# A change to a kernel

A Trainium2 kernel in raw Bass. Each change is traced through the code before it is run; then its result is given, and at the end why.

## The inputs

From the reference program:

~~~python
D_MODEL = 2048
BATCH = 1
SEQ = 256
DEPTH = 1
GRID_W = 64
CTX_LEN = 256
D_MIX = D_MODEL
GDN_HEADS = 8
GDN_DK = 128
GDN_DV = 128
GDN_W = GDN_HEADS * GDN_DV
FOURIER_W = D_MIX - GDN_W
FOURIER_GROUPS = 8
FOURIER_GC = FOURIER_W // FOURIER_GROUPS
CONV_K = 5
CHUNK = 64
D_FF = 5632
N_MOD = 9
RMS_EPS = 1e-6
L2_EPS = 1e-6
DT_MIN = 1e-3
DT_MAX = 1e-1
P_IN = 4 * GDN_W + 4 * GDN_HEADS + FOURIER_W
kernel_name = 'hybrid_gdn_fnet_macaron_prefix'
_drawn_inputs = setup_inputs
def setup_inputs(seed: int = 0) -> dict:
    key = jax.random.key(seed)
    ks = jax.random.split(key, 24)
    f32 = jnp.float32
    nrm = lambda kk, shape, fan: jax.random.normal(kk, shape, f32) * (fan ** -0.5)
    gain = lambda kk, shape: 1.0 + 0.02 * jax.random.normal(kk, shape, f32)
    dt = jnp.exp(jax.random.uniform(ks[14], (DEPTH, 2, GDN_HEADS), f32, math.log(DT_MIN), math.log(DT_MAX)))
    return {
        'x': jax.random.normal(ks[0], (BATCH, SEQ, D_MODEL), f32),
        'c': jax.random.normal(ks[1], (BATCH, D_MODEL), f32),
        'ctx': jax.random.normal(ks[2], (BATCH, CTX_LEN, D_MODEL), f32),
        'c_ctx': jax.random.normal(ks[3], (D_MODEL,), f32),
        'w_mod': 0.5 * nrm(ks[4], (DEPTH, D_MODEL, N_MOD * D_MODEL), D_MODEL),
        'b_mod': 0.02 * jax.random.normal(ks[5], (DEPTH, N_MOD * D_MODEL), f32),
        'g_pre': gain(ks[6], (DEPTH, 3, D_MODEL)),
        'g_post': gain(ks[7], (DEPTH, 3, D_MODEL)),
        'w1_gate': nrm(ks[8], (DEPTH, D_MODEL, D_FF), D_MODEL),
        'w1_up': nrm(ks[9], (DEPTH, D_MODEL, D_FF), D_MODEL),
        'w1_down': nrm(ks[10], (DEPTH, D_FF, D_MODEL), D_FF),
        'w_in': nrm(ks[11], (DEPTH, D_MODEL, P_IN), D_MODEL),
        'conv_w': nrm(ks[12], (DEPTH, CONV_K, 3 * GDN_W), CONV_K),
        'a_log': jnp.log(jax.random.uniform(ks[13], (DEPTH, 2, GDN_HEADS), f32, 1.0, 16.0)),
        'dt_bias': dt + jnp.log(-jnp.expm1(-dt)),
        'g_onorm': gain(ks[15], (DEPTH, GDN_DV)),
        'w_out': nrm(ks[16], (DEPTH, D_MIX, D_MODEL), D_MIX),
        'w2_gate': nrm(ks[17], (DEPTH, D_MODEL, D_FF), D_MODEL),
        'w2_up': nrm(ks[18], (DEPTH, D_MODEL, D_FF), D_MODEL),
        'w2_down': nrm(ks[19], (DEPTH, D_FF, D_MODEL), D_FF),
    }
def setup_inputs(seed=0):
    import zlib
    import numpy as np
    out = dict(_drawn_inputs(seed))
    spreads = {}
    factors = {'c_ctx': 3.379, 'g_pre': 5.954, 'g_post': 7.649, 'g_onorm': 8.0}
    for name, (base, spread) in spreads.items():
        noise = np.random.default_rng([zlib.crc32(name.encode()), seed]).standard_normal(out[name].shape)
        drawn = base * np.exp(spread * noise) if base else spread * noise
        out[name] = __import__('jax').numpy.asarray(drawn.astype(out[name].dtype))
    for name, factor in factors.items():
        out[name] = (out[name] * factor).astype(out[name].dtype)
    return out
~~~

## The kernel

This version passes the check below. Parts that the changes do not touch are left out, as marked.

~~~python
from contextlib import ExitStack
import numpy as np
import concourse.bass as bass
from concourse import mybir
F32 = mybir.dt.float32
F32R = mybir.dt.float32r
ALU = mybir.AluOpType
ACT = mybir.ActivationFunctionType
ds = bass.ds
P = 128
D = 2048
KT = D // P
CTX = 256
SEQ = 256
TOK = CTX + SEQ
DFF = 5632
HEADS = 8
GROUP = 512
ROUNDS = DFF // GROUP
GT = GROUP // P
# ... lines 21 to 31 left out
K_G, K_BETA, K_BG, K_GAMMA, K_KD, K_LASTF, K_LASTB, N_SC = 0, 1, 2, 3, 4, 5, 6, 7
# ... lines 33 to 35 left out
PAT_LAT = "wmm" * 8 + "w" * 4
PAT_B = "w" * 12
PAT_IN = "w" * 4
BOTH_ROWS = 3
LAT_ROWS = 4
# ... lines 41 to 44 left out
        self.iters, self.pattern = iters, pattern
        self.at = [n for n, c in enumerate(pattern) if c == "w"]
        self.mods = [n for n, c in enumerate(pattern) if c == "m"]
# ... lines 48 to 50 left out
S_A2 = Segment(S_A1, LAT_ROWS, PAT_LAT)
# ... lines 52 to 58 left out
S_F2L = Segment(S_F2, 1, PAT_B)
# ... lines 60 to 96 left out
def build_layer(nc, x, c, ctx, c_ctx, w_mod, b_mod, g_pre, g_post, w1_gate, w1_up, w1_down, w_in, conv_w,
                a_log, dt_bias, g_onorm, w_out, w2_gate, w2_up, w2_down, const1, const2, out):
    with ExitStack() as es:
        R_XN = 16512
        R_ACC = R_XN + 65536
        R_H = R_ACC + 32768
# ... lines 103 to 108 left out
        def sb(name, shape, offset, dt=F32):
            size = int(np.prod(shape[1:])) * 4
            assert offset % 32 == 0 and offset + size <= R_END, name
            return nc.alloc_sbuf_tensor_at(name, shape, dt, offset=offset)
# ... lines 113 to 122 left out
        xn = sb("xn", [P, 2, KT, TOK], R_XN, F32R)
        xn2 = sb("xn2", [P, 2, KT, SEQ], R_XN, F32R)
        x_in = sb("x_in", [P, 4, D], R_ACC)
        x_again = sb("x_again", [P, 4, D], R_XN)
        acc = sb("acc", [P, 4, D], R_ACC)
        y2 = sb("y2", [P, 2, D], R_ACC)
        h_parts = sb("h_parts", [P, 2, GT, TOK], R_H, F32R)
        h2_parts = sb("h2_parts", [P, 2, GT, SEQ], R_H, F32R)
        xt = sb("xt", [P, KT, TOK], R_XN + 4 * KT * TOK)
# ... lines 132 to 137 stand in the diff
        st_y, st_x = small("st_y", [P, 4, 4]), small("st_x", [P, 4, 2])
        sum_y, sum_x, ln_y, ln_x, r_y, r_x = (small(n, [P, 4]) for n in ("sum_y", "sum_x", "ln_y", "ln_x", "r_y", "r_x"))
        kv = sb("kv", [P, 2 * HEADS, TOK], R_ACC)
        qzf = sb("qzf", [P, 3 * HEADS, SEQ], R_TMP)
        silu_g = sb("silu_g", [P, 2, TOK], R_TMP)
        h_f32 = sb("h_f32", [P, 2, TOK], R_TMP + 4096)
        tmp = Bump(R_TMP, R_QZ)
        wk = tmp("wk", [P, 4, TOK])
# ... lines 146 to 157 left out
        post_g = cb("post_g", [P, 2, KT])
# ... lines 159 to 173 left out
        ident, ones = c1[:, 0:P], c1[:, P:2 * P]
# ... lines 175 to 211 left out
        xn_f = sb("xn_f", [P, KT, TOK], R_XN)
# ... lines 213 to 217 left out
        dft_t = c2[:, C_DFT + 2 * P:].rearrange("p (f t n) -> p f t n", f=2, t=2)
        HALVES = (slice(0, CHUNK), slice(CHUNK, P))
# ... lines 220 to 226 stand in the diff
            return a[:, n, :] if r == 0 else a[:, 2 * n:2 * n + 2, :]
        def slot_of(n, r):
# ... lines 229 to 233 left out
        def down_bank(tiles, jj, t):
# ... lines 235 to 239 left out
        WIDE_BANKS = (2, 6)
# ... lines 241 to 244 left out
        def both(m):
# ... lines 246 to 261 left out
        ps = es.enter_context(nc.psum_tensor("ps", [P, 8, 512], F32))
        def sem(name):
            return es.enter_context(nc.semaphore(name))
        vec_in, c1_in, x_re, c2_in, out_sem = sem("vec_in"), sem("c1_in"), sem("x_re"), sem("c2_in"), sem("out_sem")
        x_landed = [sem(f"x_landed{n}") for n in range(4)]
        raw_landed = [sem(f"raw_landed{n}") for n in range(RAW_SLOTS)]
        raw_free = [sem(f"raw_free{n}") for n in range(RAW_SLOTS)]
        hi_ready = sem("hi_ready")
        even_ready = sem("even_ready")
        units_done = sem("units_done")
        vecs_T, vecs_ok, c_ok, mod_T, mod_ok, mod_copied = (
            sem("vecs_T"), sem("vecs_ok"), sem("c_ok"), sem("mod_T"), sem("mod_ok"), sem("mod_copied"))
        cpad_zero = sem("cpad_zero")
        ssq_ok, ms_ok, root_ok, rb_ok, x_scaled, xT_ok, xT_used = (
# ... lines 276 to 282 stand in the diff
        in_copied = sem("in_copied")
        g_sum, u_sum = sem("g_sum"), sem("u_sum")
        def chunk_src(w, rows, r0, n_rows, col, n_cols):
            return w[0].rearrange("(k p) n -> p k n", p=P)[:, ds(r0, n_rows), ds(col, n_cols)]
        mod_half, scaled_ctx = sem("mod_half"), sem("scaled_ctx")
        xt_ok, pick_ok, mac_ctx, mod_mm = sem("xt_ok"), sem("pick_ok"), sem("mac_ctx"), sem("mod_mm")
        PER = {
# ... lines 290 to 299 left out
        hs = {k: sem(k) for k in PER}
        center_ok, conv_op, tile_ok, proj_copied, masks_in, const_ok, pz_ok = (
            sem("center_ok"), sem("conv_op"), sem("tile_ok"), sem("proj_copied"), sem("masks_in"), sem("const_ok"),
            sem("pz_ok"))
        early_in = sem("early_in")
        nsq_ok, nss_mm, nln_ok, nr_ok, norm_ok = sem("nsq_ok"), sem("nss_mm"), sem("nln_ok"), sem("nr_ok"), sem("norm_ok")
        out_ok = sem("out_ok")
        ab_sem = {k: sem(k) for k in ("ab_x", "ab_abs", "ab_e", "ab_ln", "ab_w", "ab_r0", "ab_rw", "ab_r", "ab_sp", "ab_m",
                                      "ab_me", "ab_g", "ab_b", "ab_ea", "abT", "abT_ok", "gcum", "gexp", "ab_bg")}
        class Head:
            def __init__(self, eng, h):
                self.eng, self.h = eng, h
            def wait(self, name, n=None):
                self.eng.wait_ge(hs[name], self.h * PER[name] + (PER[name] if n is None else n))
            def last(self, *names):
                self.ago(1, *names)
            def ago(self, back_by, *names):
                if self.h >= back_by:
                    for name in names:
                        self.eng.wait_ge(hs[name], (self.h - back_by + 1) * PER[name])
# ... lines 320 to 323 left out
        def _(sp):
            def load(seg, i, n, src):
# ... lines 326 to 330 left out
                dst = raw[:, slot, :].rearrange("p (k n) -> p k n", k=k)
# ... lines 332 to 386 left out
            sp.wait_ge(hs["vt_mm"], HEADS * PER["vt_mm"])
            sp.wait_ge(hs["s_ok"], HEADS * PER["s_ok"])
            sp.wait_ge(hs["p_ok"], HEADS * PER["p_ok"])
# ... lines 390 to 395 left out
            for n in range(4):
                t, c0 = n // 2, 1024 * (n % 2)
                sp.wait_ge(out_ok, n + 1)
                sp.dma_start(out[0, t * P:(t + 1) * P, c0:c0 + 1024], acc3[:, t, c0:c0 + 1024]).then_inc(out_sem, 16)
            sp.wait_ge(out_sem, 64)
        @block.gpsimd
        def _(pool):
            for n in range(RAW_SLOTS):
                pool.sem_inc(raw_free[n], 1)
            pool.sem_inc(units_done, PART_SLOTS)
            pool.sem_inc(h_ok, 1)
# ... lines 407 to 413 stand in the diff
            pool.wait_ge(mod_ok, 16)
            pool.dma_start(masks4[:].rearrange("p n c -> p (n c)"), const2[:, 0:N_FULL * P]).then_inc(masks_in, 16)
# ... lines 416 to 418 left out
            def strict_beta(a):
                a.last("n_ok")
                nc.gpsimd.tensor_tensor(strict_b[:], every(P_STRICT),
                                        sc_all[:, K_BETA, a.h, :].unsqueeze(2).to_broadcast([P, STEPS, CHUNK]),
                                        ALU.mult).then_inc(hs["sb_ok"], 1)
            pool.wait_ge(units_done, PART_SLOTS + 2 * S_OUT.weight)
            pool.wait_ge(early_in, 16)
# ... lines 426 to 433 stand in the diff
                nc.scalar.preload_act_table_set("natural_log_exp_and_others")
# ... lines 435 to 449 left out
        def mixer_act(act, split_first):
# ... lines 451 to 454 left out
            def transposed(a):
                a.wait("nT_mm")
                a.ago(2, "y_mm", "s_half")
                nc.scalar.activation(flat(n_T[:, a.h % 2]), ps[:, B_B, :], ACT.Copy).then_inc(hs["nT_ok"], 1)
# ... lines 459 to 474 left out
            def fnet_mid(m):
                m.wait("f_a")
                m.last("f_b")
                nc.scalar.activation(flat(f_mid[:]), ps[:, B_A, :], ACT.Copy).then_inc(hs["f_mid_ok"], 1)
# ... lines 479 to 504 left out
            def out_hi(b):
                b.wait("o_n2")
                nc.scalar.activation(flat(xn2[:, 0, b.h:b.h + 1, :]), o_out[:], ACT.Copy).then_inc(hs["o_hi"], 1)
            act.wait_ge(norm_ok, 2 * HEADS)
# ... lines 509 to 538 left out
        def _(act):
            def split_hi(seg, i, j, b):
# ... lines 541 to 545 left out
                if b == 0:
                    act.wait_ge(raw_landed[slot], 16 * (lap + 1) + 16 * (len(seg.pattern) // RAW_SLOTS) * i)
# ... lines 548 to 557 stand in the diff
                nc.scalar.activation(sq_junk[:, n % 4, :], src, ACT.Square, accum_out=column).then_inc(sq_ok, 1)
            def last_squares(r, N, G, a, j):
                tiles = N // P
                for t in range(tiles):
                    act.wait_ge(down_added, added(G, N) + (tiles * j + t if tiles == 4 else j) + 2)
                    square(SQ_Y[r] + tiles * j + t, a[:, t, 512 * j:512 * j + 512], st_y[:, t, j:j + 1])
            def ffn_round(seg, i, G, N, gpart, row=None, last=False, j0=0, sums=None, early=False):
                ubase = PART_SLOTS + 2 * (seg.weight + j0) + 2 * len(seg.at) * i
                for u in range(24):
                    if u in (8, 16):
                        s = u // 8 - 1
# ... lines 569 to 574 stand in the diff
                        s = u // 12
                        act.wait_ge(h_ok, 2 * G + s + 1)
                        if N == SEQ:
                            act.wait_ge(g_sum, 2 * (G - ROUNDS) + s + 1)
                            gate_in = silu_g[:, :, 0:N]
                        else:
                            act.wait_ge(units_done, ubase + u)
                            gate_in = ps[:, 4 * s:4 * s + 2, 0:N]
                        nc.scalar.activation(silu_g[:, :, 0:N], gate_in, ACT.Silu).then_inc(silu_ok, 1)
                        if sums is not None and s == 1:
                            nc.scalar.preload_act_table_set("natural_log_exp_and_others")
                    if row is not None and u == 20:
# ... lines 587 to 600 stand in the diff
            def first_copy(q, r):
                p = S_ST.pos + S_ST.mods[8 * q + 4 * r + 3]
# ... lines 603 to 605 left out
                nc.scalar.activation(mod_row_st[:, r, :], ps[:, 6 + r, :], ACT.Copy).then_inc(mod_copied, 1)
            def first_round():
# ... lines 608 to 611 left out
                for u in range(16):
                    if u in (4, 8):
                        s = u // 4 - 1
                        act.wait_ge(h_ok, s + 2)
                        nc.scalar.activation(h_parts[:, 0, 2 * s:2 * s + 2, :], h_f32[:], ACT.Copy).then_inc(h_hi, 1)
# ... lines 617 to 625 left out
            act.dma_start(vec_rows[:, V_BMOD:V_BMOD + N_MOD, :],
                          b_mod[0].rearrange("(v k p) -> k v p", p=P, k=KT)).then_inc(vec_in, 16)
# ... lines 628 to 707 left out
            def conv_silu(n):
                act.wait_ge(conv_op, conv_total(n))
                s0 = 2 * (n % 2)
                if n < KV_PAIRS:
                    dst, src = kv[:, 2 * n:2 * n + 2, :], cv[:, s0:s0 + 2, :]
                else:
                    t = 2 * (n - KV_PAIRS)
                    dst, src = qzf[:, t:t + 2, :], cv[:, s0:s0 + 2, 0:SEQ]
                nc.scalar.activation(dst, src, ACT.Silu).then_inc(tile_ok, 1)
            def evict(n, N):
                bank = pair_bank(n)
# ... lines 719 to 746 left out
            for n, (seg, i, pr) in enumerate(PROJ):
                N = TOK if n < KV_PAIRS else SEQ
                if n == KV_PAIRS:
                    act.wait_ge(xn_ok, 2 * KT)
# ... lines 751 to 770 left out
            def split_first():
                act.wait_ge(hs["p_ok"], HEADS * PER["p_ok"])
                act.wait_ge(hs["qg_ok"], HEADS)
                act.wait_ge(hs["vt_mm"], HEADS * PER["vt_mm"])
                for b in range(2):
                    unit = 2 * S_OUT.weight + b
                    act.wait_ge(raw_landed[S_OUT.pos % RAW_SLOTS], 16 * (S_OUT.pos // RAW_SLOTS + 1))
                    nc.scalar.activation(parts[:, unit % PART_SLOTS, 0, :],
                                         raw[:, S_OUT.pos % RAW_SLOTS, b * UNIT:(b + 1) * UNIT],
                                         ACT.Copy).then_inc(hi_ready, 1)
            mixer_act(act, split_first)
# ... lines 782 to 789 stand in the diff
            norms(1, 2, xn2, lambda b: split_hi(S_F2, 0, 1, b))
            ffn_round(S_F2, 0, ROUNDS, SEQ, h2_parts, early=True)
            with act.Fori(1, S_F2.iters) as i:
                ffn_round(S_F2, i, i + ROUNDS, SEQ, h2_parts)
            ffn_round(S_F2L, 0, 2 * ROUNDS - 1, SEQ, h2_parts, last=True, sums=(2, acc3))
            inv_root(6, 2, sum_y, ln_y, r_y)
        def gates_dve(dve, part):
# ... lines 797 to 808 left out
            if part == 3:
                dve.wait_ge(A["ab_r0"], 1)
                dve.wait_ge(A["ab_rw"], 1)
                nc.vector.tensor_tensor(ab_e, ab_e, ab_w, ALU.mult).then_inc(A["ab_r"], 1)
# ... lines 813 to 817 left out
            if part == 4:
                dve.wait_ge(A["ab_sp"], 1)
                dve.wait_ge(A["ab_ea"], 1)
                nc.vector.tensor_scalar(ab_x, ab_x, ealog[:, 0:1], -1.0, ALU.mult, ALU.mult).then_inc(A["ab_g"], 1)
                dve.wait_ge(A["ab_me"], 1)
                nc.vector.tensor_tensor(ab_e, ab_ln, ab_w, ALU.mult).then_inc(A["ab_b"], 1)
            if part == 5:
                dve.wait_ge(A["abT"], 1)
                for n in range(2):
                    tr = ps[:, 7, 256 * n:256 * n + 256].rearrange("p (s a h) -> p a h s", a=4, h=HEADS)
                    for half in range(2):
                        rows = slice(64 * half, 64 * half + 64)
# ... lines 830 to 837 left out
        def mixer_dve(dve, split_first):
# ... lines 839 to 915 left out
            def fnet_lo(m):
                m.wait("f_hi")
                row = flat(xn2[:, 0, m.h + HEADS:m.h + HEADS + 1, :]).bitcast(F32)
# ... lines 919 to 1044 left out
        def _(dve):
# ... lines 1046 to 1079 left out
            def first_round():
                ubase = PART_SLOTS + 2 * S_R0.weight
                for u in range(16):
                    if u in (4, 8):
# ... lines 1084 to 1086 left out
                        nc.vector.tensor_tensor(h_f32[:], silu_g[:], ps[:, 4 + 2 * s:6 + 2 * s, :], ALU.mult)\
                            .then_inc(h_ok, 1)
                        dve.wait_ge(h_hi, s + 1)
                        nc.vector.tensor_tensor(h_parts[:, 1, 2 * s:2 * s + 2, :], h_f32[:],
                                                h_parts[:, 0, 2 * s:2 * s + 2, :].bitcast(F32), ALU.subtract)\
                            .then_inc(h_split, 1)
                    split_lo(S_R0, 0, u // 2 + 1, u % 2)
                    if u >= 8 and u % 2:
                        j = (u - 9) // 2
                        for t in range(4):
                            if t < 3:
                                dve.wait_ge(down_tile, 3 * j + t + 1)
                            else:
# ... lines 1100 to 1110 stand in the diff
                        .then_inc(y_scaled, 1)
            def ffn_round(seg, i, G, N, gpart, a, row=None, last=False, j0=0, per=0, k0=0, rows=None, early=False):
                ubase = PART_SLOTS + 2 * (seg.weight + j0) + 2 * len(seg.at) * i
                for u in range(24):
                    if u in (4, 12) and N == SEQ:
                        s = u // 12
                        dve.wait_ge(units_done, ubase + u)
                        dve.wait_ge(h_ok, 2 * G + s + 1)
                        nc.vector.tensor_reduce(silu_g[:, :, 0:N], halves(4 * s), axis=mybir.AxisListType.X, op=ALU.add).then_inc(g_sum, 1)
                    if u in (8, 16):
# ... lines 1121 to 1123 left out
                        if N == SEQ:
                            nc.vector.tensor_reduce(h_f32[:, :, 0:N], halves(up), axis=mybir.AxisListType.X, op=ALU.add).then_inc(u_sum, 1)
                            dve.wait_ge(u_sum, 2 * (G - ROUNDS) + s + 1)
# ... lines 1127 to 1129 left out
                        dve.wait_ge(silu_ok, 2 * G + s + 1)
                        nc.vector.tensor_tensor(h_f32[:, :, 0:N], silu_g[:, :, 0:N], up_in, ALU.mult).then_inc(h_ok, 1)
                        dve.wait_ge(h_hi, 2 * G + s + 1)
# ... lines 1133 to 1135 left out
                    if u < 16 and u % 2 < per:
                        k = k0 + per * (u // 2) + u % 2
# ... lines 1138 to 1152 stand in the diff
                                    if e == 0:
                                        dve.wait_ge(down_tile, tiles_done(G, N) + j // 2 + 1)
                                    else:
                                        dve.wait_ge(units_done, ubase + u + 1)
                                    cols = slice(512 * (j - 1 + e), 512 * (j + e))
                                    bank = WIDE_BANKS[e]
                                    nc.vector.tensor_tensor(a[:, :, cols], a[:, :, cols], ps[:, bank:bank + 2, :],
                                                            ALU.add).then_inc(down_added, 1)
                            continue
                        for t in range(tiles):
                            if t < tiles - 1:
                                dve.wait_ge(down_tile, tiles_done(G, N) + (tiles - 1) * j + t + 1)
# ... lines 1165 to 1170 left out
            def first_place(q, r):
                dve.wait_ge(mod_T, 2 * q + r + 1)
                cols = slice(4 * q, 4 * q + 4)
# ... lines 1174 to 1181 left out
            def place_mod(row):
                dve.wait_ge(mod_T, row + 7)
# ... lines 1184 to 1200 left out
            nc.vector.tensor_copy(vecT[:].rearrange("p a b -> p (a b)"), ps[:, 6, 0:N_VEC * KT]).then_inc(vecs_ok, 1)
# ... lines 1202 to 1217 left out
            def coefs(r):
                for s in range(1 if r else 0, 2):
                    nc.vector.scalar_tensor_tensor(post_g[:, s, :], modT[:, 3 * r + 2, s, :], (0.5, 1.0, 0.5)[r],
                                                   vecT[:, V_GPOST + r, :], ALU.mult, ALU.mult).then_inc(coef_ok, 1)
                    if r < 2:
                        nc.vector.scalar_tensor_tensor(pre_a[:, s, :], modT[:, 3 * r + 4, s, :], 1.0,
                                                       vecT[:, V_GPRE + r + 1, :], ALU.add, ALU.mult).then_inc(coef_ok, 1)
            def v_of(k):
# ... lines 1226 to 1229 left out
                for s in range(2):
                    nc.vector.tensor_scalar(wk[:, k % 2, s * CTX:(s + 1) * CTX],
                                            xt[:, k, s * CTX:(s + 1) * CTX],
                                            pre_a[:, s, k:k + 1], modT[:, 0, s, k:k + 1],
                                            ALU.mult, ALU.add).then_inc(v_ok, 1)
# ... lines 1235 to 1254 left out
            with dve.Fori(0, S_A2.iters - 1) as i:
                ffn_round(S_A2, i, i + 7, TOK, h_parts, acc, i + 5, per=2)
            coefs(0)
            ffn_round(S_A2, S_A2.iters - 1, ROUNDS - 1, TOK, h_parts, acc, S_A2.iters + 4, per=2, rows=0)
# ... lines 1259 to 1261 left out
            def residual(r, num, a, resid, dst_rows, done):
                for n in range(2 * num):
                    t, cols = n // 2, slice(1024 * (n % 2), 1024 * (n % 2) + 1024)
# ... lines 1265 to 1273 stand in the diff
                residual(r, num, a, resid, rows_of(r), x_ok)
                next_units(0)
                total(st_x[:, 0:num, :], sum_x[:, 0:num], SQ_X[r] + 2 * num)
                dve.wait_ge(rb_ok, 3 + 2 * r)
                nc.vector.tensor_tensor(rdiag[:, 0:num, :], ident.unsqueeze(1).to_broadcast([P, num, P]),
                                        r_x[:, 0:num].unsqueeze(2).to_broadcast([P, num, P]), ALU.mult)\
# ... lines 1280 to 1285 left out
                for n in range(0, 4 * num, 2):
# ... lines 1287 to 1289 left out
                    for h in range(2):
                        k, s = half_of(r, n + 1, h)
                        nc.vector.tensor_scalar(wk[:, (n + 1) % 4, SEQ * h:SEQ * h + SEQ],
                                                ps[:, item_bank(n + 1), SEQ * h:SEQ * h + SEQ],
                                                pre_a[:, s, k:k + 1], modT[:, 3 * (r + 1), s, k:k + 1],
                                                ALU.mult, ALU.add).then_inc(v_dv, 1)
# ... lines 1296 to 1300 left out
            def conv(n, q):
# ... lines 1302 to 1306 left out
                for e in range(2):
                    bank, slot = pair_bank(n) + e, 2 * (n % 2) + e
# ... lines 1309 to 1311 left out
                    for span in range(0 if n < KV_PAIRS else 1, 2):
# ... lines 1313 to 1322 left out
                        nc.vector.scalar_tensor_tensor(o, s_, tap, o, ALU.mult, ALU.add).then_inc(conv_op, 1)
                        pos += 1
            def norm_scale(h):
# ... lines 1326 to 1328 left out
                nc.vector.tensor_tensor(k2, k2, r_k, ALU.mult).then_inc(norm_ok, 1)
                dve.wait_ge(nr_ok, 2 * h + 2)
                nc.vector.tensor_tensor(qzf[:, h, :], qzf[:, h, :], r_q, ALU.mult).then_inc(norm_ok, 1)
# ... lines 1332 to 1347 left out
            norm_scale(HEADS - 1)
            coefs(1)
            mixer_dve(dve, lambda: split_first(S_OUT))
            for q in range(4):
# ... lines 1352 to 1361 stand in the diff
            ffn_round(S_F2, 0, ROUNDS, SEQ, h2_parts, acc3, early=True)
            with dve.Fori(1, S_F2.iters) as i:
# ... lines 1364 to 1371 stand in the diff
            residual(2, 2, acc3, y2, [acc3[:, 0, :], acc3[:, 1, :]], out_ok)
        def gates_pe(pe, part):
# ... lines 1374 to 1394 left out
        def mixer_pe(pe):
            def mm(o, lhsT, rhs, start=True, stop=True):
                return nc.tensor.matmul(o, lhsT, rhs, start=start, stop=stop)
# ... lines 1398 to 1446 left out
            def gamma_rows(m, a):
# ... lines 1448 to 1450 left out
                for c_ in range(LSTEPS):
                    g1 = sc_all[:, K_G, m.h, 4 + c_:5 + c_].to_broadcast([P, P])
# ... lines 1453 to 1498 left out
            def solve_w(m):
# ... lines 1500 to 1502 left out
                for s in range(STEPS):
                    for half, c_ in enumerate((s, high_block(back(s)))):
                        rows = HALVES[half]
# ... lines 1506 to 1508 left out
            def solve_v(m, g):
# ... lines 1510 to 1512 left out
                for s in range(4 * g, 4 * g + 4):
                    for half, c_ in enumerate((s, high_block(back(s)))):
                        rows = HALVES[half]
# ... lines 1516 to 1631 left out
        def _(pe):
            def mm(o, lhsT, rhs, start, stop):
                return nc.tensor.matmul(o, lhsT, rhs, start=start, stop=stop)
# ... lines 1635 to 1697 left out
            def transpose_mod(row):
                pe.wait_ge(mod_copied, row + 7)
# ... lines 1700 to 1702 left out
            def down_unit(seg, i, j, jj, b, G, N, hp, first=False):
                slot = unit_ready(seg, i, j, b)
                tiles = N // P
                again = 1 if tiles == 4 else 2
                pe.wait_ge(h_split, 2 * G + b + 1)
                if jj == 0 and b == 0:
                    if first:
                        pe.wait_ge(h_ok, 2 * G + 3)
                    pe.wait_ge(silu_ok, 2 * G + 2)
                for t in range(tiles):
                    o = ps[:, down_bank(tiles, jj, t), :]
                    if jj >= again and b == 0:
                        pe.wait_ge(down_added, added(G, N) + tiles * (jj - again) + t + 2)
# ... lines 1716 to 1725 left out
            def wide_down(seg, i, j, jp, k, G, hp):
                slot = unit_ready(seg, i, j, k % 2)
                pe.wait_ge(h_split, 2 * G + k // 2 + 1)
                if jp == 0 and k == 0:
                    pe.wait_ge(silu_ok, 2 * G + 2)
                for e in range(2):
                    if jp and k == 0:
                        pe.wait_ge(down_added, added(G, SEQ) + e + 2)
                    for t in range(2):
                        o = ps[:, WIDE_BANKS[e] + t, :]
                        h_hi_, h_lo_ = hp[:, 0, k, P * t:P * t + P], hp[:, 1, k, P * t:P * t + P]
                        w_hi, w_lo = (parts[:, slot, x_, 512 * e:512 * e + 512] for x_ in range(2))
                        mm(o, h_hi_, w_hi, k == 0, False)
                        mm(o, h_hi_, w_lo, False, False)
                        last = mm(o, h_lo_, w_hi, False, k == GT - 1)
# ... lines 1741 to 1755 stand in the diff
                if turned[r] == 0:
                    pe.wait_ge(rdiag_ok, r + 1)
                for n in range(turned[r], upto):
                    if n >= 6:
                        m = n - 6
                        pe.wait_ge(v_dv if m % 2 else v_ok, (VD_AT if m % 2 else V_AT)[r] + 2 * (m // 2 + 1))
                    o = ps[:, item_bank(n), :]
                    for e in range(4):
                        k, t = (n, e) if r == 0 else (2 * n + e // 2, e % 2)
                        last = mm(o[:, P * e:P * e + P], src[t][:, P * k:P * k + P], rdiag[:, t, :], True, True)
                    last.then_inc(xT_ok, 1)
                turned[r] = max(turned[r], upto)
            def first_round():
                pe.wait_ge(mod_ok, 9)
                pe.wait_ge(mod_copied, 8)
                for j in range(4):
                    for b in range(2):
                        wide_unit(S_R0, 0, j, b, ((4, 5), (6, 7))[j // 2], TOK, xn)
# ... lines 1774 to 1780 stand in the diff
                    if j == 0:
                        pe.wait_ge(h_ok, 2 * G + 1)
                    if j == 2:
                        pe.wait_ge(down_added, added(G, N) + 1)
                    if j == 4 and mods is not None:
                        pe.wait_ge(mod_ok, mods)
                    if j == 6:
                        pe.wait_ge(silu_ok, 2 * G + 1)
# ... lines 1789 to 1795 stand in the diff
                    for b in range(2):
                        if N == SEQ:
# ... lines 1798 to 1808 stand in the diff
                        transpose_mod(row)
            pe.wait_ge(c1_in, 16)
            pe.wait_ge(vec_in, 16 * 9)
            for v in range(N_VEC):
                nc.tensor.transpose(ps[:, 6, v * KT:(v + 1) * KT], vec_rows[:, v, :], c1[0:KT, 0:KT])
            for t in range(TAPS):
                o = N_VEC * KT + 24 * t
# ... lines 1816 to 1843 left out
            with pe.Fori(0, S_A1.iters) as i:
                for half in range(2):
                    ffn_round(S_A1, i, 2 * i + 1 + half, TOK, xn, h_parts, i + 9, i + 2 if half else None,
# ... lines 1847 to 1855 stand in the diff
                pe.wait_ge(nsq_ok, 2 * h + 1)
                mm(ps[:, 6, :], ones, spare(h % 2), True, True).then_inc(nss_mm, 1)
                pe.wait_ge(nsq_ok, 2 * h + 2)
                mm(ps[:, 7, 0:SEQ], ones, spare(2)[:, h % 2, :], True, True).then_inc(nss_mm, 1)
            lat = xn[:, :, :, CTX:TOK]
            for n, (seg, i, pr) in enumerate(PROJ):
                N, a = (TOK, xn) if n < KV_PAIRS else (SEQ, lat)
# ... lines 1863 to 1865 left out
                elif was >= CONV_PAIRS:
                    pe.wait_ge(proj_copied, was - CONV_PAIRS + 1)
# ... lines 1868 to 1874 stand in the diff
                        gates_pe(pe, 0)
                    if (n, uu) == (11, 0):
                        gates_pe(pe, 1)
                    v = 4 * (n - Z_PAIRS) + uu
# ... lines 1879 to 1890 left out
            pe.wait_ge(hs["o_lo"], HEADS)
            pe.wait_ge(hs["f_lo"], HEADS)
            for q in range(4):
                if q >= 2:
                    pe.wait_ge(y_scaled, YS_AT[1] + q - 1)
                for u in range(8):
                    slot = unit_ready(S_OUT, q, u // 2, u % 2)
                    for t in range(2):
                        o = ps[:, 2 * (q % 2) + t, :]
                        for kk in range(2):
                            k = 2 * u + kk
                            a_hi, a_lo = xn2[:, 0, k, P * t:P * t + P], xn2[:, 1, k, P * t:P * t + P]
                            w_hi, w_lo = (parts[:, slot, e, 512 * kk:512 * kk + 512] for e in range(2))
                            mm(o, a_hi, w_hi, k == 0, False)
# ... lines 1905 to 1918 stand in the diff
def kernel(**inputs):
    import concourse.bacc as _bacc
# ... lines 1921 to 1923 left out
    for name in _INS:
        a = np.ascontiguousarray(inputs[name])
        arrays[f"in_{name}"] = a
        args.append(nc.dram_tensor(f"in_{name}", a.shape, mybir.dt.from_np(a.dtype), kind="ExternalInput").ap())
# ... lines 1928 to 1934 left out
~~~

## The check

Each version is built for the chip and then run in the instruction-level simulator with its race detector on. The run must end, and the outputs must be finite and agree with the reference within bounds. A version can fail by a data race, a semaphore race, a deadlock, NaN or inf, wrong values, a read of memory that it has not written, or a refusal by the build. The simulator fills memory that was never written with NaN and refuses most reads of bytes that still belong to an earlier tile.

## Change 1, to the kernel above

~~~diff
--- before.py
+++ after.py
@@ -132,6 +132,8 @@
         x1 = sb("x1", [P, 2, D], R_H)
         acc3 = sb("acc3", [P, 2, D], R_ACC + 16384)
         gr = sb("gr", [P, 2, D], R_XN + 32768)
+        gr_mid = sb("gr_mid", [P, D], R_ACC + 16384)
+        gain_rows = nc.dram_tensor("gain_rows", [4, D], F32, kind="Internal").ap()
         sq_junk = sb("sq_junk", [P, 4, 512], R_XN + 49152)
         sq_wide = sb("sq_wide", [P, 2, 1024], R_XN + 49152)
         small = Bump(R_XN + 57344, R_ACC)
@@ -220,7 +222,7 @@
         SQ_Y, SQ_X = (0, 24, 36), (16, 32)
         X_AT, XT_AT, XN_AT, VH_AT = (0, 8), (16, 32), (16, 32), (16, 32)
         V_AT, VD_AT = (32, 48), (0, 16)
-        GR_AT, YS_AT = (0, 8, 12), (0, 8, 12)
+        GR_AT, YS_AT = (32, 48, 64), (0, 8, 12)
         def item_bank(n):
             return 2 + n % 6
         def item(a, r, n):
@@ -276,7 +278,7 @@
             sem("ssq_ok"), sem("ms_ok"), sem("root_ok"), sem("rb_ok"), sem("x_scaled"), sem("xT_ok"), sem("xT_used"))
         v_ok, v_dv, v_hi, xn_ok = sem("v_ok"), sem("v_dv"), sem("v_hi"), sem("xn_ok")
         sq_ok, x_ok, rdiag_ok = sem("sq_ok"), sem("x_ok"), sem("rdiag_ok")
-        gr_mm, gr_ok = sem("gr_mm"), sem("gr_ok")
+        row_out, gr_ok = sem("row_out"), sem("gr_ok")
         coef_ok, y_scaled, ln_ok, acc3_zero = sem("coef_ok"), sem("y_scaled"), sem("ln_ok"), sem("acc3_zero")
         silu_ok, h_ok, h_hi, h_split, down_tile, down_added = (
             sem("silu_ok"), sem("h_ok"), sem("h_hi"), sem("h_split"), sem("down_tile"), sem("down_added"))
@@ -407,7 +409,17 @@
             pool.sem_inc(down_added, 1)
             pool.sem_inc(in_copied, 2)
             pool.sem_inc(mod_ok, 1)
+            def gain_out(n, s, coefs_done):
+                pool.wait_ge(coef_ok, coefs_done)
+                pool.dma_start(gain_rows[n].rearrange("(k p) -> p k", p=P), post_g[:, s, :]).then_inc(row_out, 16)
+            def gain_in(n, dst):
+                pool.wait_ge(row_out, 16 * (n + 1))
+                pool.dma_start(dst, gain_rows[n:n + 1, :].to_broadcast([P, D])).then_inc(gr_ok, 16)
+            gain_out(0, 0, 4)
+            gain_out(1, 1, 4)
             pool.wait_ge(units_done, PART_SLOTS + 2 * S_KV.weight - 8)
+            gain_in(0, gr[:, 0, :])
+            gain_in(1, gr[:, 1, :])
             for t in range(4):
                 src = (ctx if t < 2 else x)[0, (t % 2) * P:(t % 2 + 1) * P, :]
                 pool.dma_start(x_again[:, t, :], src).then_inc(x_re, 16)
@@ -426,8 +438,13 @@
             pool.wait_ge(ab_sem["abT_ok"], 4)
             for h in range(HEADS):
                 strict_beta(Head(pool, h))
-            pool.wait_ge(hs["vt_mm"], HEADS * PER["vt_mm"])
+            gain_out(2, 1, 6)
+            pool.wait_ge(hs["qk_mm"], HEADS)
+            gain_in(2, gr_mid[:])
+            pool.wait_ge(y_scaled, YS_AT[2])
             nc.gpsimd.memset(acc3[:], 0.0).then_inc(acc3_zero, 1)
+            gain_out(3, 1, 7)
+            gain_in(3, gr[:, 0, :])
         def gates_act(act, part):
             A = ab_sem
             if part == 0:
@@ -548,10 +565,6 @@
                 act.wait_ge(units_done, unit + 1 + 2 * len(seg.at) * i)
                 nc.scalar.activation(parts[:, unit % PART_SLOTS, 0, :], raw[:, slot, b * UNIT:(b + 1) * UNIT],
                                      ACT.Copy).then_inc(hi_ready, 1)
-            def rows_out(n, r, s, q):
-                act.wait_ge(gr_mm, GR_AT[r] + n + 1)
-                nc.scalar.activation(gr[:, s, 512 * q:512 * q + 512], ps[:, (0, 4, 0)[r] + (n % 2 if r != 1 else n), :],
-                                     ACT.Copy).then_inc(gr_ok, 1)
             def square(n, src, column):
                 if n >= 4:
                     act.wait_ge(sq_ok, n - 3)
@@ -569,6 +582,9 @@
                         act.wait_ge(h_ok, 2 * G + s + 2)
                         nc.scalar.activation(gpart[:, 0, 2 * s:2 * s + 2, :], h_f32[:, :, 0:N],
                                              ACT.Copy).then_inc(h_hi, 1)
+                    if sums is not None and u in ((18, 20, 22), (), (20,))[sums[0]]:
+                        for j in ((u - 18) // 2,) if sums[0] == 0 else (0, 1):
+                            last_squares(sums[0], N, G, sums[1], j)
                     if not (last and u >= 22) and not (early and u < 2):
                         split_hi(seg, i, j0 + u // 2 + 1, u % 2)
                     if u in (4, 12):
@@ -587,14 +603,6 @@
                         act.wait_ge(mod_mm, row - 1)
                         act.wait_ge(mod_ok, row + 7)
                         nc.scalar.activation(mod_row[:], ps[:, 7, :], ACT.Copy).then_inc(mod_copied, 1)
-                    if sums is not None and u >= 16:
-                        r, a = sums
-                        j, b = (u - 16) // 2, u % 2
-                        if b == 0:
-                            for s in range(N // SEQ):
-                                rows_out(j * (N // SEQ) + s, r, s, j)
-                        elif j > r // 2:
-                            last_squares(r, N, G, a, j - 1 - r // 2)
                 if sums is not None:
                     for j in range(3 - sums[0] // 2, 4):
                         last_squares(sums[0], N, G, sums[1], j)
@@ -782,8 +790,6 @@
             for q in range(4):
                 for u in range(8):
                     split_hi(S_OUT, q, u // 2 + 1, u % 2)
-                    if q == 0 and u >= 3 and u < 7:
-                        rows_out(u - 3, 1, 0, u - 3)
                 act.wait_ge(units_done, PART_SLOTS + 2 * S_OUT.weight + 8 * (q + 1))
                 for t in range(2):
                     square(SQ_Y[1] + 2 * q + t, ps[:, 2 * (q % 2) + t, :], st_y[:, t, q:q + 1])
@@ -1100,11 +1106,11 @@
                                 dve.wait_ge(units_done, ubase + u + 1)
                             nc.vector.tensor_copy(acc[:, t, 512 * j:512 * j + 512], ps[:, down_bank(4, j, t), :])\
                                 .then_inc(down_added, 1)
-            def scale_rows(r, N, a, j):
+            def scale_rows(r, N, a, j, pairs=None):
                 tiles = N // P
                 cols = slice(512 * j, 512 * j + 512)
-                for s in range(tiles // 2):
-                    dve.wait_ge(gr_ok, GR_AT[r] + (tiles // 2) * j + s + 1)
+                for s in range(tiles // 2) if pairs is None else pairs:
+                    dve.wait_ge(gr_ok, GR_AT[r])
                     dve.wait_ge(sq_ok, SQ_Y[r] + tiles * j + 2 * s + 2)
                     nc.vector.tensor_tensor(a[:, 2 * s:2 * s + 2, cols], a[:, 2 * s:2 * s + 2, cols],
                                             gr[:, s, cols].unsqueeze(1).to_broadcast([P, 2, 512]), ALU.mult)\
@@ -1138,15 +1144,14 @@
                         if k == 0 and row is not None:
                             dve.wait_ge(mod_mm, row - 2)
                         mac(seg, i, k, k, per == 1)
+                    if rows is not None and u in ((18, 20, 22), (), (20,))[rows]:
+                        for j in ((u - 18) // 2,) if rows == 0 else (0, 1):
+                            scale_rows(rows, N, a, j)
                     if not (last and u >= 22) and not (early and u < 2):
                         split_lo(seg, i, j0 + u // 2 + 1, u % 2)
                     if u >= 16 and u % 2:
                         j, tiles = (u - 17) // 2, N // P
                         cols = slice(512 * j, 512 * j + 512)
-                        if rows == 0 and j:
-                            scale_rows(rows, N, a, j - 1)
-                        if rows == 2 and j > 1:
-                            scale_rows(rows, N, a, j - 2)
                         if tiles == 2:
                             if j % 2:
                                 for e in range(2):
@@ -1265,9 +1270,11 @@
                     nc.vector.scalar_tensor_tensor(dst_rows[t][:, cols], a[:, t, cols], r_y[:, t:t + 1],
                                                    resid[:, t, cols], ALU.mult, ALU.add).then_inc(done, 1)
             def norms(r, num, a, resid, dst, next_units):
+                if r == 0:
+                    scale_rows(0, TOK, a, 3, (0,))
                 total(st_y[:, 0:num, :], sum_y[:, 0:num], SQ_Y[r] + 4 * num)
                 if r == 0:
-                    scale_rows(0, TOK, a, 3)
+                    scale_rows(0, TOK, a, 3, (1,))
                     dve.wait_ge(x_re, 64)
                 dve.wait_ge(y_scaled, YS_AT[r + 1])
                 dve.wait_ge(rb_ok, 2 + 2 * r)
@@ -1352,10 +1359,10 @@
                 for u in range(8):
                     split_lo(S_OUT, q, u // 2 + 1, u % 2)
                 cols = slice(512 * q, 512 * q + 512)
-                dve.wait_ge(gr_ok, GR_AT[1] + q + 1)
+                dve.wait_ge(gr_ok, GR_AT[1])
                 dve.wait_ge(sq_ok, SQ_Y[1] + 2 * q + 2)
                 nc.vector.tensor_tensor(y2[:, :, cols], ps[:, 2 * (q % 2):2 * (q % 2) + 2, :],
-                                        gr[:, 0, cols].unsqueeze(1).to_broadcast([P, 2, 512]), ALU.mult)\
+                                        gr_mid[:, cols].unsqueeze(1).to_broadcast([P, 2, 512]), ALU.mult)\
                     .then_inc(y_scaled, 1)
             norms(1, 2, y2, x1, xn2, lambda b: split_lo(S_F2, 0, 1, b))
             dve.wait_ge(acc3_zero, 1)
@@ -1364,8 +1371,8 @@
                 ffn_round(S_F2, i, i + ROUNDS, SEQ, h2_parts, acc3)
             coefs(2)
             ffn_round(S_F2L, 0, 2 * ROUNDS - 1, SEQ, h2_parts, acc3, last=True, rows=2)
+            scale_rows(2, SEQ, acc3, 2)
             total(st_y[:, 0:2, :], sum_y[:, 0:2], SQ_Y[2] + 8)
-            scale_rows(2, SEQ, acc3, 2)
             scale_rows(2, SEQ, acc3, 3)
             dve.wait_ge(y_scaled, YS_AT[2] + 4)
             dve.wait_ge(rb_ok, 6)
@@ -1741,15 +1748,6 @@
                     if k == GT - 1 and e == 0:
                         last.then_inc(down_tile, 1)
                 last.then_inc(units_done, 1)
-            def rows_of_gain(n, r, s, q):
-                bank = (0, 4, 0)[r] + (n % 2 if r != 1 else n)
-                pe.wait_ge(coef_ok, (4, 6, 7)[r])
-                if r != 1 and n >= 2:
-                    pe.wait_ge(gr_ok, GR_AT[r] + n - 1)
-                for c in range(4):
-                    g1 = post_g[:, s if r == 0 else 1, 4 * q + c:4 * q + c + 1].to_broadcast([P, P])
-                    last = mm(ps[:, bank, P * c:P * c + P], g1, ident, True, True)
-                last.then_inc(gr_mm, 1)
             turned = [0, 0]
             def turn(r, upto):
                 src = rows_of(r)
@@ -1774,7 +1772,7 @@
                 for j in range(4):
                     for b in range(2):
                         down_unit(S_R0, 0, 4 + j, j, b, 0, TOK, h_parts, True)
-            def ffn_round(seg, i, G, N, a, hp, mods=None, row=None, j0=0, both=False, last_of=None, follow=None):
+            def ffn_round(seg, i, G, N, a, hp, mods=None, row=None, j0=0, both=False, follow=None):
                 for j in range(8):
                     s = j // 4
                     kind = (j // 2) % 2
@@ -1789,7 +1787,7 @@
                     banks = (((0, 1), (2, 3)), ((4, 5), (0, 1)))[s][kind]
                     for b in range(2):
                         if follow is not None and j < 2:
-                            turn(1, min(KT // 2, 2 * (2 * j + b + 1) + 4))
+                            turn(1, min(KT // 2, 2 * (2 * j + b + 1) + 6))
                             pe.wait_ge(xn_ok, follow + 2 * (2 * j + b + 1))
                         wide_unit(seg, i, j0 + j, b, banks, N, a, N == SEQ)
                 for j in range(4):
@@ -1798,11 +1796,6 @@
                             wide_down(seg, i, j0 + 8 + j, j // 2, 2 * (j % 2) + b, G, hp)
                         else:
                             down_unit(seg, i, j0 + 8 + j, j, b, G, N, hp)
-                        if last_of is not None and b == 0:
-                            if j == 0:
-                                pe.wait_ge(h_ok, 2 * G + 3)
-                            for s in range(N // SEQ):
-                                rows_of_gain(j * (N // SEQ) + s, last_of, s, j)
                     if j == 0 and row is not None:
                         mod_reduce(seg, i, row, both)
                     if j == 2 and row is not None:
@@ -1847,9 +1840,8 @@
                               12 * half, True)
             with pe.Fori(0, S_A2.iters - 1) as i:
                 ffn_round(S_A2, i, i + 7, TOK, xn, h_parts, i + 12, i + 5)
-            ffn_round(S_A2, S_A2.iters - 1, ROUNDS - 1, TOK, xn, h_parts, S_A2.iters + 11, S_A2.iters + 4, last_of=0)
+            ffn_round(S_A2, S_A2.iters - 1, ROUNDS - 1, TOK, xn, h_parts, S_A2.iters + 11, S_A2.iters + 4)
             pe.wait_ge(down_added, 1 + 16 * ROUNDS)
-            pe.wait_ge(gr_ok, 8)
             def norm_sums(h):
                 if h:
                     pe.wait_ge(nln_ok, 2 * h)
@@ -1868,7 +1860,7 @@
                 bank = pair_bank(n)
                 for uu in range(4):
                     if n == 0:
-                        turn(0, min(KT, 4 * (uu + 1) + 4))
+                        turn(0, min(KT, 4 * (uu + 1) + 6))
                         pe.wait_ge(xn_ok, XN_AT[0] + 4 * (uu + 1))
                     wide_unit(seg, i, 2 * pr + uu // 2, uu % 2, (bank, bank + 1), N, a)
                     if (n, uu) == (10, 1):
@@ -1905,14 +1897,11 @@
                             mm(o, a_hi, w_lo, False, False)
                             last = mm(o, a_lo, w_hi, False, k == KT - 1)
                     last.then_inc(units_done, 1)
-                    if q == 0 and u < 4:
-                        rows_of_gain(u, 1, 1, u)
-            pe.wait_ge(gr_ok, GR_AT[1] + 4)
             pe.wait_ge(y_scaled, YS_AT[1] + 4)
             ffn_round(S_F2, 0, ROUNDS, SEQ, xn2, h2_parts, follow=XN_AT[1])
             with pe.Fori(1, S_F2.iters) as i:
                 ffn_round(S_F2, i, i + ROUNDS, SEQ, xn2, h2_parts)
-            ffn_round(S_F2L, 0, 2 * ROUNDS - 1, SEQ, xn2, h2_parts, last_of=2)
+            ffn_round(S_F2L, 0, 2 * ROUNDS - 1, SEQ, xn2, h2_parts)
     return nc
 _INS = ["x", "c", "ctx", "c_ctx", "w_mod", "b_mod", "g_pre", "g_post", "w1_gate", "w1_up", "w1_down", "w_in",
         "conv_w", "a_log", "dt_bias", "g_onorm", "w_out", "w2_gate", "w2_up", "w2_down"]
~~~

### Trace

1. The hunks in order.
 - Names: `gr_mid` [P, D] at R_ACC+16384, on acc3's bytes; DRAM `gain_rows` [4, D].
 - `GR_AT` becomes (32, 48, 64); `row_out` replaces `gr_mm`.
 - Pool: `gain_out` and `gain_in` DMAs, with the acc3 memset moved behind `y_scaled` 12.
 - ACT: `rows_out` is gone; squares move to u = 18, 20, 22 or u = 20.
 - DVE: `scale_rows` moves likewise, waits for `GR_AT[r]`, and S_OUT reads `gr_mid`.
 - PE: `rows_of_gain` and its waits are gone; `turn` runs 6 items ahead instead of 4.

2. Sizes. `gr` is 2*2048*4 = 16384 bytes from R_XN+32768 and ends where `sq_junk` starts, at R_XN+49152. `gr_mid` takes 8192 bytes, R_ACC+16384 to R_ACC+24576; `y2` takes R_ACC to R_ACC+16384. There is no overlap between them, and no SBUF growth.

3. First use of `gr`. It lies on the low half of `xn` (4*16*512 = 32768 bytes). Can PE still read `xn` when gain_in(0) writes? The pool first waits `PART_SLOTS + 2 * S_KV.weight - 8`, and the 8 remaining units are the down units (4 j by 2 b), which read h_parts. Every wide unit has finished, so this closes.

4. Operands. post_g[:, s, :] is [128, 16] and the DRAM view "(k p) -> p k" is [128, 16] with a 4-byte last run, 2048 short descriptors in all. That is slow but legal by the Trainium skill's DMA page. The broadcast read repeats a source only, which that page allows.

5. `coef_ok`: coefs(0) gives 4, coefs(1) 2 (s = 1 only), coefs(2) 1, so 4, 6 and 7 fit the three calls. Can coefs(1) overwrite post_g[:, 1] while gain_out(1) reads? DVE waits gr_ok 32 in scale_rows(0) beforehand; gain_in(1) was issued after row_out 32. Before coefs(2), DVE waits gr_ok 48, behind row_out 48. Closed.

6. `row_out`, by hand. The pool runs `gain_out(0, 0, 4)` and then `gain_out(1, 1, 4)`; each waits coef_ok 4, already met for the second, and each adds 16 to the same semaphore. Nothing waits on row_out between the two issues. Then comes the units_done wait, then gain_in(0) with `pool.wait_ge(row_out, 16 * (n + 1))`, a wait for 16.
 The possible contributions are 16 from the first DMA and 16 from the second, both outstanding. The value 16 may be 8 + 8, or a mixture such as 15 + 1.

7. Does the shared pool queue close that? The Trainium skill's page "DMA: Bandwidth & Descriptors" says that a DMA's 16 counts come from engines that finish independently, and that with two DMAs in flight on one semaphore the lower threshold can pass before the first has landed. It asks for one semaphore per in-flight slot. The same page denies completion order to two DMAs of one queue.
 Does units_done close it? That counts PE units, and no PE unit up to that count waits on anything that follows row_out; the old `coef_ok` and `gr_mm` links are removed. The interval is long, but it is time and not an order. So wait 16 can be met by different increments, and the read of gain_rows[0] is not ordered behind all of its write.

8. Later values. gain_in(1) waits 32, the total of both, and is sound. gain_out(2) is issued after that, so 48 has one producer; gain_out(3) follows the wait for 48, so 64 is sound. For gr_ok, waits 32, 48 and 64 each cover everything issued so far: gain_in(2) comes after strict_beta, hence after norms(0). Only the wait for 16 is open.

9. `gr_mid` against `kv`. kv covers R_ACC with 2048 bytes a tile, so gr_mid is tiles 8 to 11. The old memset waited vt_mm for all heads; the DMA now waits `hs["qk_mm"]` at HEADS. PE completes matmuls in order, but the order of vt and qk in mixer_pe, and PER["qk_mm"], are among the lines left out. Nothing printed decides it.

10. Memset. It waits y_scaled 12: 8 from round 0 and 4 from S_OUT, whose DVE instructions read gr_mid. So all reads precede the zeroing, and DVE waits acc3_zero after norms(1). gain_in(2) is issued before that pool wait, so S_OUT's gr_ok 48 is not held back by it. No cycle.

11. Squares and scaling. For r = 0, ACT handles j = 0, 1, 2 at u = 18, 20, 22 and j = 3 afterwards; DVE adds j at u = 17, 19, 21, 23. At u = 18, the add for j = 0 needs units through 17, split at u = 15 and earlier. ACT then feeds sq_ok to DVE's u = 18. No cycle appears. For r = 2, u = 20 takes j 0 and 1, after the wide add at u = 19; j 2 and 3 follow the loop on both engines. With the two halves of j = 3 in norms(0), y_scaled still sums to 8 counts.

12. Turning ahead. With r = 1 the first call now reaches 8 items. Items 6 and 7 reuse banks 2 and 3 and wait on v_ok and v_dv for items 0 and 1. PE's wide units with j < 2 use banks 0 and 1, and j = 2, 3 use banks 2 and 3 only after xn_ok follow+8. With r = 0 the first call reaches 10, items 6 to 9 waiting on 0 to 3, whose drains are on ACT and DVE. These hold.

13. Removed PE waits. Bank 0 and 1 use after the last A2 round is behind `down_added` 1 + 16*ROUNDS, later than DVE's read of the up banks. F2's banks 0 and 1 are behind y_scaled 12. Both close.

14. Weighing. The wait for 16 in gain_in(0), with two 16-count DMAs outstanding, is a semaphore race on every schedule as far as ordering goes, though late timing makes correct values likely. The gr_mid write could be a data race, but only unseen lines could show it. The forecast is a semaphore race; the main doubt is whether the detector treats the pool queue's increments as ordered.

Verdict before the run: it fails with a semaphore race (chance of passing: 30 in 100).

### Result

The version was refused by the build.

~~~text
ValueError: Your last dimension for gain_rows ap.ap=[[1, 128], [128, 16]] isn't contiguous! This results in O(n) DMAs for 1 element each. Fix or silence with `dma_start(..., allow_slow_non_contiguous=True)` or `with nc.allow_non_contiguous_dma(reason=...)`, which add [1, 1] padding
  line 1921, in kernel: build_layer(nc, *args, res)
  line 403, in build_layer: @block.gpsimd
  line 418, in _: gain_out(0, 0, 4)
  line 414, in gain_out: pool.dma_start(gain_rows[n].rearrange("(k p) -> p k", p=P), post_g[:, s, :]).then_inc(row_out, 16)
~~~

## Trying a fix

The message refuses `gain_out(0, 0, 4)`: the destination pattern [[1, 128], [128, 16]] belongs to `gain_rows`, whose view "(k p) -> p k" steps 128 elements in its last dimension, so each of 2048 descriptors would carry one element. Step 4 counted these short runs but took them for legal. The change set this off by storing a partition-major `post_g` slice in k-major order. A repair without the allowance that the message offers has to keep both DMAs contiguous. Storing as (p k) gives runs of 16 elements, and the broadcast read stays one run; the reordering then belongs in the strided operand of the two DVE multiplies. Moving it to the `gain_in` source would only repeat the refusal. Step 6 found a second slip: `gain_in(0)` waits for 16 with two DMAs outstanding on `row_out`. It is mended too, by waiting for 32.

~~~diff
--- before.py
+++ after.py
@@ -412,7 +412,7 @@
             def gain_out(n, s, coefs_done):
                 pool.wait_ge(coef_ok, coefs_done)
-                pool.dma_start(gain_rows[n].rearrange("(k p) -> p k", p=P), post_g[:, s, :]).then_inc(row_out, 16)
+                pool.dma_start(gain_rows[n].rearrange("(p k) -> p k", p=P), post_g[:, s, :]).then_inc(row_out, 16)
             def gain_in(n, dst):
-                pool.wait_ge(row_out, 16 * (n + 1))
+                pool.wait_ge(row_out, 16 * max(n + 1, 2))
                 pool.dma_start(dst, gain_rows[n:n + 1, :].to_broadcast([P, D])).then_inc(gr_ok, 16)
             gain_out(0, 0, 4)
@@ -1107,4 +1107,9 @@
                             nc.vector.tensor_copy(acc[:, t, 512 * j:512 * j + 512], ps[:, down_bank(4, j, t), :])\
                                 .then_inc(down_added, 1)
+            def gain_cols(g, j):
+                by_k = g.rearrange("q (p k) -> q k p", p=P)
+                return by_k[:, 4 * j:4 * j + 4, :].unsqueeze(1).to_broadcast([P, 2, 4, P])
+            def in_tiles(b):
+                return b.rearrange("q t (k p) -> q t k p", p=P)
             def scale_rows(r, N, a, j, pairs=None):
                 tiles = N // P
@@ -1113,6 +1118,6 @@
                     dve.wait_ge(gr_ok, GR_AT[r])
                     dve.wait_ge(sq_ok, SQ_Y[r] + tiles * j + 2 * s + 2)
-                    nc.vector.tensor_tensor(a[:, 2 * s:2 * s + 2, cols], a[:, 2 * s:2 * s + 2, cols],
-                                            gr[:, s, cols].unsqueeze(1).to_broadcast([P, 2, 512]), ALU.mult)\
+                    nc.vector.tensor_tensor(in_tiles(a[:, 2 * s:2 * s + 2, cols]), in_tiles(a[:, 2 * s:2 * s + 2, cols]),
+                                            gain_cols(gr[:, s, :], j), ALU.mult)\
                         .then_inc(y_scaled, 1)
             def ffn_round(seg, i, G, N, gpart, a, row=None, last=False, j0=0, per=0, k0=0, rows=None, early=False):
@@ -1362,6 +1367,6 @@
                 dve.wait_ge(gr_ok, GR_AT[1])
                 dve.wait_ge(sq_ok, SQ_Y[1] + 2 * q + 2)
-                nc.vector.tensor_tensor(y2[:, :, cols], ps[:, 2 * (q % 2):2 * (q % 2) + 2, :],
-                                        gr_mid[:, cols].unsqueeze(1).to_broadcast([P, 2, 512]), ALU.mult)\
+                nc.vector.tensor_tensor(in_tiles(y2[:, :, cols]), in_tiles(ps[:, 2 * (q % 2):2 * (q % 2) + 2, :]),
+                                        gain_cols(gr_mid[:, :], q), ALU.mult)\
                     .then_inc(y_scaled, 1)
             norms(1, 2, y2, x1, xn2, lambda b: split_lo(S_F2, 0, 1, b))
~~~

Both sides of the store now end in a contiguous run of 16, and element k*128+p of a gain is read at p*16+k, so the values match. The wait for 32 covers both outstanding stores; later thresholds and all other counts stay. New risk: the DVE operands have three free dimensions, one with a broadcast step. The refusal may also have hidden a race of the `gr_mid` load against reads of `kv`, where the wait changed from `vt_mm` to `qk_mm`. Chance of passing: 66 in 100.

The patched version passed the check.

The run confirms that contiguous stores with the reordering in the two DVE multiplies build and give right values in the simulator; the patched version was not run on a chip. The fault is cured and the change kept. The wait for 32 was not tested alone. It holds `gain_in(0)` behind the second store too, an overlap given up that a semaphore per store would keep. The forecast's possible `gr_mid` race was not reported.

## Why change 1 failed

In raw Bass, as here, the builder's `dma_start` refuses an access pattern whose last dimension is strided, like this one's step of 128, unless the call or its context allows it; the rule comes from the message. The Trainium skill's page "DMA: Bandwidth & Descriptors" gives the cost behind it, one descriptor per element. Before the change `post_g` did not pass through DRAM: `rows_of_gain` spread `post_g` by matmuls into PSUM, and `rows_out` copied the rows to `gr`.

On a chip. The build refuses this version, so no program exists and nothing reaches a chip.

The trace in hindsight. Step 4 went wrong. It named the 4-byte last run and the 2048 descriptors, then closed with "slow but legal by the Trainium skill's DMA page". That page gives the cost of a non-contiguous last dim, which is no promise that the builder accepts one. The printed call showed the last step of 128 and no allowance argument; the builder's check itself shows up only in the message, so it had to be known beforehand.

Step 14, resting on steps 6 and 7, ranked a semaphore race first, although a build refusal comes before any simulation. The fault they named, a wait for 16 with two 16-count DMAs outstanding, is a sound reading by the DMA page; what the race detector would have reported on it was not run. The patched version waits for 32 there. Step 9 left `gr_mid` against `kv` open; the patched version keeps the `qk_mm` wait and passed the check, but the lines that would show the order are among those left out.

To carry over. For each `dma_start` added in raw Bass with a rearranged or stepped DRAM view, work out the step of the last dimension; if it is strided, look for `allow_slow_non_contiguous=True` or `nc.allow_non_contiguous_dma`, since there the builder refuses the call without one.
